# Four-layer transformer trunk alternating sequence mixing and product-key expert layers

A Trainium2 kernel in Tile, and a series of changes to it. Each change is traced through the code, then its result is given.

The kernel keeps a 512-token residual in SBUF, with blocks 1 to 3 parked in DRAM during the expert layers, and runs two mixing layers and two expert layers over it. Operands of the weight matmuls are split into a rounded `hi` part and a `lo` remainder; products collect in PSUM banks of tags "a" and "b". In `peer_body`, blocks 1 to 3 sweep all 128 expert groups with gate products `wh` and `wl`, while block 0 gathers its selected rows by indirect DMA. The `weight` method streams matrices through the rotating tags `raw`, `whi` and `wlo`. Data dependences, slot releases and the issue edges of `issue_after` and `chain` order the engines.

## The inputs

The reference program's inputs, by name, type and shape:

~~~text
x: float32 [1, 512, 1024]
ev_norm_mix: float32 [1, 1024]
ev_w_in: float32 [1, 1024, 2576]
ev_conv_w: float32 [1, 31, 512]
ev_conv_b: float32 [1, 512]
ev_conv_ln_g: float32 [1, 512]
ev_conv_ln_b: float32 [1, 512]
ev_gate_w2: float32 [1, 16, 256]
ev_gate_b: float32 [1, 256]
ev_gla_norm_g: float32 [1, 128]
ev_w_out: float32 [1, 1024, 1024]
od_norm_mix: float32 [1, 1024]
od_w_in: float32 [1, 1024, 3088]
od_fgate_b: float32 [1, 16]
od_q_norm_g: float32 [1, 64]
od_k_norm_g: float32 [1, 64]
od_w_out: float32 [1, 1024, 1024]
ffn_norm: float32 [2, 1024]
peer_wq: float32 [2, 1024, 2048]
peer_keys: float32 [2, 8, 2, 128, 128]
peer_u: float32 [2, 16384, 1024]
peer_v: float32 [2, 16384, 1024]
~~~

## The kernel

This version passes the check below. Parts that the changes do not touch are left out, as marked.

~~~python
import concourse.bass as bass
import concourse.tile as tile
from concourse import mybir
F32 = mybir.dt.float32
F32R = mybir.dt.float32r
BF16 = mybir.dt.bfloat16
I32 = mybir.dt.int32
U32 = mybir.dt.uint32
U8 = mybir.dt.uint8
AF = mybir.ActivationFunctionType
ALU = mybir.AluOpType
AX = mybir.AxisListType
PSUM = bass.MemoryType.PSUM
DRAM = bass.MemoryType.DRAM
P = 128
D = 1024
T = 512
NB = T // P
KD = D // P
EPS = 1e-6
NE1 = 128
SLOTS = 128
HEADS = 8
TOPK = 16
DB = (1, 2, 3)
BLOCKS = (1, 2, 3, 0)
TD = len(DB) * P
TG = 16
NTG = TD // TG
EC = 8
KEEP = 24
ROWS = 5
LAG = 2
AHEAD = 4
WQU = 4
PLAIN = 4
QTAIL = 3
TAIL = 12
SETTLE = 7
NEG = -3.0e38
TILE = {"schedule_with_timeline_sim": True}
class Trunk:
    def __init__(self, tc, A, out):
        self.tc, self.nc, self.A, self.out = tc, tc.nc, A, out
    def split(self, raw, hi, lo, eng=None):
        first = self.nc.scalar.activation(hi, raw, AF.Copy)
        self.last_lo = (eng or self.nc.vector).tensor_tensor(lo, raw, hi.bitcast(F32), op=ALU.subtract)
        return first
    def raw(self, src):
        raw = self.ws.tile([P, D], F32, tag="raw", name="raw", bufs=4)
        self.last_raw = self.nc.sync.dma_start(raw, src)
        return raw
    def weight(self, src, shape=None, eng=None, after=None):
        nc = self.nc
        raw = self.early.pop(0) if self.early else self.raw(src)
        hi = self.ws.tile([P, D], F32R, tag="whi", name="whi", bufs=3)
        lo = self.ws.tile([P, D], F32R, tag="wlo", name="wlo", bufs=3)
        if after:
            with self.tc.issue_after(after.ins):
                self.last_hi = self.split(raw, hi, lo, eng)
        else:
            self.last_hi = self.split(raw, hi, lo, eng)
        if shape:
            a, b = shape
            hi = hi.rearrange("p (a b) -> p a b", a=a)
            lo = lo.rearrange("p (a b) -> p a b", a=a)
        return hi, lo
    def bank(self, shape=None, name="bank"):
        return self.ps.tile(shape or [P, 512], F32, tag="a", name=name, bufs=6)
    def mm3(self, out, lh, ll, rh, rl, first, last):
        mm = self.nc.tensor.matmul
        mm(out, lh, rh, start=first, stop=False)
        mm(out, lh, rl, start=False, stop=False)
        return mm(out, ll, rh, start=False, stop=last)
    def load_gain(self, i):
        self.grow = self.np.tile([P, D], F32, name="grow", bufs=1)
        self.nc.sync.dma_start(self.grow, self.A["gains"][i:i + 1].to_broadcast([P, D]))
    def norm(self, i, blocks=3):
        nc = self.nc
        pool = self.tc.tile_pool(name=f"rms{i}", bufs=1, side="right", reuse_waits="tile")
        rp = pool.__enter__()
        xs = {}
        def scale(b, dst=None):
            ss = self.np.tile([P, 1], F32, name="ss", bufs=NB)
            rs = self.np.tile([P, 1], F32, name="rs", bufs=NB)
            xs[b] = rp.tile([P, D], F32, name="xs", bufs=blocks) if dst is None else dst
            self.last_sq = nc.scalar.activation(xs[b], self.xb[b], AF.Square, accum_out=ss)
            nc.vector.tensor_scalar(ss, ss, 1.0 / D, EPS, op0=ALU.mult, op1=ALU.add)
            nc.gpsimd.tensor_tensor(rs, ss, self.mhalf, op=ALU.pow)
            nc.vector.scalar_tensor_tensor(xs[b], self.xb[b], rs, self.grow, op0=ALU.mult, op1=ALU.mult)
        def flip(b, hT):
            for c in range(2):
                p = self.bank([P, 4, P])
                for k in range(4):
                    kk = (4 * c + k) * P
                    mm = nc.tensor.transpose(p[:, k], xs[b][:, kk:kk + P], self.ident)
                hi, lo = [h[:, 4 * c:4 * c + 4, b * P:(b + 1) * P] for h in hT]
                nc.scalar.activation(hi, p, AF.Copy)
                nc.vector.tensor_tensor(lo, p, hi.bitcast(F32), op=ALU.subtract)
            return mm
        def close():
            pool.__exit__(None, None, None)
            if i + 1 < 4:
                self.load_gain(i + 1)
        return scale, flip, close
    def keep(self):
        self.kept = self.dp.tile([len(DB), P, D], F32, name="kept")
    def chain(self):
        last = []
        def run(f, *args):
            if last:
                with self.tc.issue_after(last.pop().ins):
                    last.append(f(*args))
            else:
                last.append(f(*args))
            return last[0]
        return run
    def new_hT(self):
        hi = self.hp.tile([P, KD, T], F32R, tag="hhi", name="hhi")
        lo = self.hp.tile([P, KD, T], F32R, tag="hlo", name="hlo")
        return hi, lo
    def proj_T(self, src, hT, eng=None, between=None, after=None):
        wh, wl = self.weight(src, (KD, P), eng, after)
        p = self.bank()
        for k in range(KD):
            self.mm3(p, wh[:, k], wl[:, k], hT[0][:, k], hT[1][:, k], k == 0, k == KD - 1)
            if between and k % 2:
                between()
        return p
    def rows(self, hT):
        return [[h[:, k] for k in range(KD)] for h in hT]
    def proj_nat(self, srcs, hT, lead=0, order=range(4), done=None, between=None, eng=None):
        start, rest = self.nat_parts(srcs, hT, lead, order, done, between, eng)
        for b in range(NB if lead else 0):
            start(b)
        return rest()
    def nat_parts(self, srcs, hT, lead=0, order=range(4), done=None, between=None, eng=None):
        acc = [self.bank() for _ in range(NB)]
        def load(kps):
            return [(kp, *self.weight(srcs[kp], (2, 512), eng)) for kp in kps]
        def sweep(ws, blocks):
            for kp, wh, wl in ws:
                for a in range(2):
                    k = 2 * kp + a
                    for b in blocks:
                        s = slice(b * P, (b + 1) * P)
                        mm = self.mm3(acc[b], hT[0][k][:, s], hT[1][k][:, s], wh[:, a], wl[:, a],
                                      kp == order[0] and a == 0, kp == order[-1] and a == 1)
            return mm
        first = load(order[:lead])
        def rest():
            end = 1 if done else 4
            for kp in order[lead:end]:
                sweep(load([kp]), range(NB))
                if between:
                    between()
            if done:
                ws = load(order[end:])
                done([lambda b, w=w: sweep([w], [b]) for w in ws], acc)
            return acc
        return lambda b: sweep(first, [b]), rest
    def small_weight(self, sp, src, n, name):
        nc = self.nc
        raw = sp.tile([P, KD, n], F32, name=name + "r")
        nc.sync.dma_start(raw, src)
        hi = sp.tile([P, KD, n], F32R, name=name + "h")
        lo = sp.tile([P, KD, n], F32R, name=name + "l")
        self.split(raw, hi, lo)
        return hi, lo
    def out_proj(self, w, yT, i, order=range(4), hT=None, between=None, middle=None):
        nc = self.nc
        def add(c, b, acc):
            xa = self.xb[b][:, c * 512:(c + 1) * 512]
            nc.vector.tensor_tensor(xa, xa, acc, op=ALU.add)
        def ends(sweeps, acc):
            run = self.chain()
            def finish(b):
                add(1, b, acc[b])
                if b:
                    nc.sync.dma_start(self.kept[b - 1], self.xb[b])
                    scale(b)
            for b in DB:
                for f in sweeps:
                    run(f, b)
                finish(b)
            for n, f in enumerate(sweeps):
                if hT and n == 0:
                    run(flip, 1, hT)
                    run(flip, 2, hT)
                if hT and n == 2:
                    run(flip, 3, hT)
                run(f, 0)
            finish(0)
            self.run = run
        for b, acc in enumerate(self.proj_nat(w[0], yT, order=order, between=between)):
            add(0, b, acc)
        if middle:
            middle()
        self.keep()
        self.next_norm = scale, flip, _ = self.norm(i)
        self.proj_nat(w[1], yT, order=order, done=ends)
    def log_sigmoid(self, sp, z, shape, dst):
        nc = self.nc
        e = sp.tile(shape, F32, name="ls_e", tag="t2", bufs=self.t2)
        u = sp.tile(shape, F32, name="ls_u", tag="t2", bufs=self.t2)
# ... lines 206 to 209 left out
        l = sp.tile(shape, F32, name="ls_l", tag="t2", bufs=self.t2)
# ... lines 211 to 213 left out
        nc.vector.tensor_tensor(dst, dst, u, op=ALU.add)
    def rsqrt(self, dst, src):
        nc = self.nc
        nc.scalar.activation(dst, src, AF.Ln, bias=self.epsc)
        self.last_exp = nc.scalar.activation(dst, dst, AF.Exp, scale=-0.5)
    def mix_even(self):
        nc, tc, A = self.nc, self.tc, self.A
        hT = self.new_hT()
        self.grow = self.np.tile([P, D], F32, name="grow", bufs=1)
        with tc.tile_pool(name="gain", bufs=1, side="right", reuse_waits="tile") as gp:
            g = gp.tile([1, D], F32, name="g")
            row = gp.tile([1, P], F32, name="row")
# ... lines 226 to 234 left out
        with tc.tile_pool(name="m0c", bufs=1) as sc:
# ... lines 236 to 242 left out
    def mix_even_body(self, hT, sc):
        nc, tc, A = self.nc, self.tc, self.A
        self.t2 = 5
        with tc.tile_pool(name="m0", bufs=1) as sp, tc.tile_pool(name="m0b", bufs=2) as sb:
            cw = sc.tile([P, 4, 31], F32, name="cw")
            nc.sync.dma_start(cw, A["conv_w"])
            ch = sc.tile([P, 3, 4], F32, name="ch")
            nc.sync.dma_start(ch, A["conv_c"])
            gw2 = sc.tile([17, 256], F32, name="gw2")
            nc.sync.dma_start(gw2, A["gate_w"])
            glg = sc.tile([P, 1], F32, name="glg")
            nc.sync.dma_start(glg, A["gla_g"])
            masks = sc.tile([P, 7, T // 2], U8, name="masks")
            wi = A["w_in0"]
            qT = sp.tile([P, 2, T], F32, name="qT")
            kT = sp.tile([P, 2, T], F32, name="kT")
            v = sp.tile([P, NB, 512], F32, name="v")
            la = sp.tile([P, NB, 256], F32, name="la")
            bT = sp.tile([P, 2, T], F32, name="bT")
            upad = sp.tile([P, 4, 30 + T], F32, name="upad")
            y = sp.tile([P, 4, T], F32, name="y")
            sr = sp.tile([P, 4, T], F32, name="sr")
            qe = sp.tile([P, 2, T], F32, name="qe")
            kd = sp.tile([P, 2, T], F32, name="kd")
            eb = sp.tile([P, 2, NB], F32, name="eb")
            kn = sp.tile([P, 2, 3, P], F32, name="kn")
            st = sp.tile([P, 2, 3, P], F32, name="st")
            at = sp.tile([P, 4, NB, P], F32, name="at")
# ... lines 271 to 273 left out
            def pump(n):
                for _ in range(min(n, len(later))):
                    later.pop(0)()
            PEFROM = (31, 31, 20, 0)
            conv = {}
            def taps(i, j0, j1):
                for j in range(j0, j1):
                    u, w = upad[:, i, j:j + T], cw[:, i, j:j + 1]
                    if j >= PEFROM[i]:
                        if j == PEFROM[i]:
                            conv[i] = self.ps.tile([P, T], F32, tag="b", name="pc", bufs=2)
                        dg = sb.tile([P, P], F32, name="dg", bufs=3)
# ... lines 286 to 295 left out
            def glu(i, mid=None):
# ... lines 297 to 300 left out
                sg = sb.tile([P, T], F32, name="sg", tag="t2", bufs=self.t2)
# ... lines 302 to 306 left out
            def ends(i):
                f = sb.tile([P, T], F32, name="f", tag="t2", bufs=self.t2)
                nc.scalar.activation(f, bT[:, i], AF.Exp)
                nc.vector.tensor_copy(eb[:, i], f.rearrange("p (b t) -> p b t", b=NB)[:, :, P - 1])
                nc.gpsimd.tensor_tensor(qe[:, i], qT[:, i], f, op=ALU.mult)
                f2 = sb.tile([P, NB, P], F32, name="f", tag="t2", bufs=self.t2)
                nc.gpsimd.tensor_tensor(f2, b4[:, i, :, P - 1:P].to_broadcast([P, NB, P]), b4[:, i], op=ALU.subtract)
                nc.scalar.activation(f2, f2, AF.Exp)
                nc.gpsimd.tensor_tensor(kd[:, i], kT[:, i], f2.rearrange("p b t -> p (b t)"), op=ALU.mult)
# ... lines 316 to 330 left out
            def diagonal(i):
                p = [self.bank([P, NB, P]) for h in range(2)]
                for b in range(NB):
                    t = slice(b * P, (b + 1) * P)
                    for h in range(2):
                        s = slice(h * 64, (h + 1) * 64)
                        nc.tensor.matmul(p[h][:, b], kT[s, i, t], qT[s, i, t], start=True, stop=True)
                for h in range(2):
                    nc.vector.tensor_tensor(at[:, 2 * i + h], p[h], self.ident[:, None, :].to_broadcast([P, NB, P]),
                                            op=ALU.mult)
            def factors(i, l):
# ... lines 342 to 344 left out
                f = sb.tile([P, T], F32, name="f", tag="t2", bufs=self.t2)
# ... lines 346 to 350 left out
                kf = sb.tile([P, T], F32, name="kf", bufs=3)
                qf = sb.tile([P, T // 2], F32, name="qf", bufs=3)
# ... lines 353 to 356 left out
            def level(i, l):
# ... lines 358 to 360 left out
                if l >= 0:
# ... lines 362 to 370 left out
                    for h in range(2):
                        dst = at[:, 2 * i + h].rearrange("p b t -> p (b t)")
                        dst = dst.rearrange("p (n h m) -> p n h m", h=2, m=m)[:, :, 1]
                        nc.vector.copy_predicated(dst, mk, p[h].rearrange("p (n m) -> p n m", m=m))
            def values(lead=0):
                acc = self.proj_nat(A["w_v0"][0], self.rows(hT), lead, between=lambda: both(1))
                for b in range(NB):
                    nc.scalar.activation(v[:, b], acc[b], AF.Copy)
            gh, gl = self.small_weight(sc, A["w_glr"], 16, "wg")
            glrT = sp.tile([17, T], F32, name="glrT")
            first = nc.vector.memset(glrT, 1.0)
            def gate():
                pg = self.bank([16, 512])
                for k in range(KD):
                    self.mm3(pg, gh[:, k], gl[:, k], hT[0][:, k], hT[1][:, k], k == 0, k == KD - 1)
                nc.vector.tensor_copy(glrT[0:16], pg)
            def exp_set():
                with tc.issue_after(self.last_sigmoid.ins):
                    nc.scalar.preload_act_table_set("natural_log_exp_and_others")
            def decays():
                exp_set()
                for hb in range(2):
                    pz = self.bank([P, 2, 256])
                    for bb in range(2):
                        b = 2 * hb + bb
                        nc.tensor.matmul(pz[:, bb], glrT[:, b * P:(b + 1) * P], gw2, start=True, stop=True)
                    self.log_sigmoid(sb, pz, [P, 2, 256], la[:, 2 * hb:2 * hb + 2])
            def sums(i):
                p = self.bank()
                for b in range(NB):
                    nc.tensor.matmul(p[:, b * P:(b + 1) * P], la[:, b, i * P:(i + 1) * P], self.tri[:, 0:P],
                                     start=True, stop=True)
                nc.scalar.activation(bT[:, i], p, AF.Copy, scale=1.0 / 16.0)
            def qk(i):
                p = self.proj_T(wi[8 + i], hT)
                nc.scalar.activation(qT[:, i], p, AF.Copy, scale=0.125)
                pump(1)
                p = self.proj_T(wi[10 + i], hT)
                nc.scalar.activation(kT[:, i], p, AF.Copy)
                pump(1)
            def load_masks():
                for l in range(7):
                    mf = sb.tile([P, T // 2], F32, name="mf", tag="t2", bufs=self.t2)
                    nc.sync.dma_start(mf, A["masks"][:, l])
                    nc.gpsimd.tensor_copy(masks[:, l], mf)
# ... lines 416 to 436 left out
            def both(n):
                for _ in range(n):
                    if gla:
                        gla.pop(0)()
                    pump(1)
            def gates(i):
                p = self.proj_T(wi[12 + i], hT, between=lambda: both(1))
                nc.scalar.activation(sr[:, i], p, AF.Copy)
                e = sb.tile([P, T], F32, name="sg", tag="t2", bufs=self.t2)
                nc.scalar.activation(e, p, AF.Exp, scale=-1.0)
                nc.scalar.activation(e, e, AF.Ln, bias=1.0)
                nc.scalar.activation(e, e, AF.Exp, scale=-1.0)
                nc.vector.tensor_tensor(sr[:, i], sr[:, i], e, op=ALU.mult)
# ... lines 450 to 457 left out
            def attend(hd):
# ... lines 459 to 467 left out
                sq = sb.tile([P, T], F32, name="sq", tag="t2", bufs=self.t2)
                nc.scalar.activation(sq, po, AF.Square)
                return po, sq
            def finish(hd, p, sq):
                pn = self.ps.tile([P, T], F32, tag="b", name="pn", bufs=2)
                nc.tensor.matmul(pn, self.o128, sq, start=True, stop=True)
                rs = sb.tile([P, T], F32, name="rs", tag="t2", bufs=self.t2)
                self.rsqrt(rs, pn)
                nc.vector.tensor_tensor(rs, p, rs, op=ALU.mult)
                nc.vector.scalar_tensor_tensor(sr[:, hd], rs, glg, sr[:, hd], op0=ALU.mult, op1=ALU.mult)
                return self.split(sr[:, hd], yb[0][:, 4 + hd], yb[1][:, 4 + hd])
            def centre():
                pm = self.bank()
                for i in range(4):
                    nc.tensor.matmul(pm, self.o512, y[:, i], start=(i == 0), stop=(i == 3))
                for i in range(4):
                    nc.vector.tensor_tensor(y[:, i], y[:, i], pm, op=ALU.subtract)
            def scale():
                pq = self.bank()
                for i in range(4):
                    sq = sb.tile([P, T], F32, name="sq", tag="t2", bufs=self.t2)
                    nc.scalar.activation(sq, y[:, i], AF.Square)
                    nc.tensor.matmul(pq, self.o512, sq, start=(i == 0), stop=(i == 3))
                rs = sb.tile([P, T], F32, name="rs", tag="t2", bufs=self.t2)
                self.rsqrt(rs, pq)
                for i in range(4):
                    e = nc.gpsimd if i % 2 else nc.vector
                    e.tensor_tensor(y[:, i], y[:, i], rs, op=ALU.mult)
            centre()
            both(len(gla))
            yb = self.new_hT()
            scale()
            a0 = attend(0)
            a1 = attend(1)
# ... lines 502 to 506 left out
            last = finish(3, *a3)
            with tc.issue_after(last.ins):
                for i in range(4):
                    nc.scalar.activation(y[:, i], y[:, i], AF.Silu, scale=ch[:, 1, i:i + 1], bias=ch[:, 2, i:i + 1])
                    self.split(y[:, i], yb[0][:, i], yb[1][:, i])
            self.out_proj(A["w_out0"], self.rows(yb), 1, (2, 3, 0, 1))
            self.hT = None
    def mix_odd(self):
        nc, tc, A = self.nc, self.tc, self.A
        with tc.issue_after(self.last_gelu.ins), tc.issue_after(self.last_act.ins):
            nc.scalar.preload_act_table_set("natural_log_exp_and_others")
        hT = self.new_hT()
        with tc.tile_pool(name="m1c", bufs=1) as sc:
            start, rest = self.nat_parts(A["w_v1"][0], self.rows(hT), 2, eng=nc.gpsimd)
            scale, flip, close = self.norm(2)
            for b in range(NB):
                scale(b)
                flip(b, hT)
                start(b)
            close()
            self.mix_odd_body(hT, sc, rest)
    def mix_odd_body(self, hT, sc, rest):
        nc, tc, A = self.nc, self.tc, self.A
        self.t2 = 4
        with tc.tile_pool(name="m1", bufs=1) as sp:
            pool = tc.tile_pool(name="m1b", bufs=2)
            sb = pool.__enter__()
            qkg = sc.tile([P, 2], F32, name="qkg")
            nc.sync.dma_start(qkg, A["qk_g"])
            nc.vector.tensor_scalar(qkg[:, 0:1], qkg[:, 0:1], 0.125, None, op0=ALU.mult)
            fb = sc.tile([16, 1], F32, name="fb")
            nc.sync.dma_start(fb, A["fgate_b"])
            nmask = sc.tile([P, P], BF16, name="nmask")
            nmf = sc.tile([P, P], F32, name="nmf")
            nc.sync.dma_start(nmf, A["negmask"])
            nc.vector.tensor_copy(nmask, nmf)
            idb = sc.tile([P, P], BF16, name="idb")
            nc.vector.tensor_copy(idb, self.ident)
            v = sp.tile([P, NB, D], F32, name="v")
            def vproj(c, acc):
                for b in range(NB):
                    nc.scalar.activation(v[:, b, c * 512:(c + 1) * 512], acc[b], AF.Copy)
            fh, fl = self.small_weight(sc, A["w_fz"], 16, "wf")
            pf = self.bank([16, T])
            for k in range(KD):
                self.mm3(pf, fh[:, k], fl[:, k], hT[0][:, k], hT[1][:, k], k == 0, k == KD - 1)
            vproj(0, rest())
            fz = sb.tile([16, T], F32, name="fz", tag="t2", bufs=self.t2)
            nc.vector.tensor_scalar(fz, pf, fb, None, op0=ALU.add)
            self.log_sigmoid(sb, fz, [16, T], fz)
            lfn = sp.tile([P, NB, 16], F32, name="lfn")
            cT = sp.tile([16, 2, T], F32, name="cT")
            def sums_in():
                pl = self.bank([P, NB, 16])
                for b in range(NB):
                    nc.tensor.transpose(pl[:, b], fz[:, b * P:(b + 1) * P], self.ident[0:16, 0:16])
                nc.vector.tensor_copy(lfn, pl)
            def sums_out():
                pc = self.bank([16, T])
                for b in range(NB):
                    nc.tensor.matmul(pc[:, b * P:], lfn[:, b], self.tri[:, 0:T - b * P], start=(b == 0),
                                     stop=(b == NB - 1), skip_group_check=True)
                nc.vector.tensor_copy(cT[:, 0], pc)
                nc.vector.tensor_scalar(cT[:, 1], pc, -1.0, None, op0=ALU.mult)
            wi = A["w_in1"]
            oT = sp.tile([P, KD, T], F32R, name="ohi"), sp.tile([P, KD, T], F32R, name="olo")
            aug, PT, po = {}, {}, {}
            qk = [[sp.tile([66, 2, T], F32, name=f"{x}a{j}") for j in range(2)] for x in "qk"]
# ... lines 575 to 578 left out
            def project(hp, w, between=None):
                p = self.proj_T(wi[8 * w + hp], hT, between=between)
                sq = sb.tile([P, T], F32, name="sq", tag="t2", bufs=self.t2)
                nc.scalar.activation(sq, p, AF.Square)
                squares[hp, w] = p, sq
            def normalise(hp, w):
# ... lines 585 to 587 left out
                rs = sb.tile([P, T], F32, name="rs", tag="t2", bufs=self.t2)
# ... lines 589 to 597 left out
            def logits(u):
# ... lines 599 to 604 left out
                nm = sb.tile([P, 1], F32, name="nm", bufs=4)
                nc.vector.tensor_reduce(nm, pS[:, 0:n], axis=AX.X, op=ALU.max, negate=True)
                e = sb.tile([P, T], F32, name="pr", bufs=4)
                den = sb.tile([P, 1], F32, name="den", bufs=4)
# ... lines 609 to 612 left out
            def flip(u):
                hp, h, i = u
                if i == 0:
                    PT[hp, h] = sb.tile([P, NB, T], F32, name="PT")
                n = (i + 1) * P
                e = pr.pop(u)
                pT = self.bank([P, NB, P])
                for kb in range(i + 1):
                    nc.tensor.transpose(pT[:, kb], e[:, kb * P:(kb + 1) * P], self.ident)
                dst = PT[hp, h][:, 0:i + 1, i * P:n]
                if i == 3:
                    nc.scalar.activation(dst, pT[:, 0:i + 1], AF.Copy)
                else:
                    nc.vector.tensor_copy(dst, pT[:, 0:i + 1])
            def values(hp, h):
                if h == 0:
                    po[hp] = self.ps.tile([P, T], F32, tag="b", name="po", bufs=2)
# ... lines 630 to 639 left out
            AHEAD = 3
            at = iter(range(len(units) + AHEAD + 1))
            def unit():
                n = next(at, None)
                if n is None:
                    return
                if n < len(units):
                    logits(units[n])
                if 0 <= n - AHEAD < len(units):
                    flip(units[n - AHEAD])
                if n - AHEAD - 1 >= 0 and units[n - AHEAD - 1][2] == NB - 1:
                    values(*units[n - AHEAD - 1][:2])
# ... lines 652 to 665 left out
    def open_x(self):
        self.xp = self.tc.tile_pool(name=f"x{self.nx}", bufs=1, side="right")
        self.nx += 1
        x = self.xp.__enter__().tile([P, NB - 1, D], F32, name="x")
        self.xb = [self.x0] + [x[:, b] for b in range(NB - 1)]
    def close_x(self):
        self.xp.__exit__(None, None, None)
    def peer(self, L):
        nc, tc, A = self.nc, self.tc, self.A
        with tc.tile_pool(name=f"ph{L}", bufs=1) as hp0:
            h0 = hp0.tile([P, D], F32, name="h0")
# ... lines 677 to 687 left out
            def last():
                self.run(flip, 0, hT)
                close()
                self.close_x()
            with tc.tile_pool(name=f"pe{L}", bufs=1) as sp, tc.tile_pool(name=f"pb{L}", bufs=2) as sb:
                self.peer_body(L, hT, h0, last, sp, sb)
    def topk(self, sb, s, n, v, i):
        nc = self.nc
        nc.vector.max(v[:, 0:8], s)
        nc.vector.max_index(i[:, 0:8], v[:, 0:8], s)
        t = sb.tile([P, n], F32, name="tk", tag=f"tk{n}")
        nc.vector.match_replace(t, v[:, 0:8], s, NEG)
        nc.vector.max(v[:, 8:16], t)
        nc.vector.max_index(i[:, 8:16], v[:, 8:16], t)
    def route(self, sb, s, E, SC, hd):
        nc = self.nc
        n = NB
        v1 = sb.tile([P, n, 2, TOPK], F32, name="v1")
        i1 = sb.tile([P, n, 2, TOPK], U32, name="i1")
# ... lines 707 to 709 left out
        cand = sb.tile([P, n, 64], F32, name="cand")
# ... lines 711 to 715 left out
        j = sb.tile([P, n, TOPK], U32, name="j")
        for b in range(n):
            self.topk(sb, cand[:, b], 64, SC[:, b, hd], j[:, b])
        dx = sb.tile([P, 2, n, TOPK], BF16, name="dx")
# ... lines 720 to 722 left out
        jf = sb.tile([P, n, TOPK], F32, name="jf")
        nc.vector.tensor_copy(jf, j)
        pl = sb.tile([P, 2, n, TOPK], BF16, name="pl")
        nc.vector.tensor_copy(pl[:, 0], jf)
        bits = sb.tile([P, 3, n, TOPK], U32, name="bits")
        j2 = sb.tile([P, 3, n, TOPK], F32, name="j2")
# ... lines 729 to 733 left out
        oh = sb.tile([P, 2 * n, TOPK * TOPK], BF16, name="oh")
# ... lines 735 to 747 left out
    def gates(self, sb, SC):
# ... lines 749 to 751 left out
        d = sb.tile([P, NB * HEADS], F32, name="gd")
# ... lines 753 to 758 left out
    def peer_body(self, L, hT, h0, last, sp, sb):
# ... lines 760 to 764 left out
        G = self.dp.tile([NTG, P, NE1 * TG], F32, name="G")
        aside = self.dp.tile([NE1 - KEEP, P, TD], F32, name="aside")
        E = sp.tile([P, 2, NB, HEADS, TOPK], F32, name="E")
        S = sp.tile([P, NB, HEADS, TOPK], F32, name="S")
        ids = sp.tile([P, SLOTS], I32, name="ids")
        idf = sp.tile([P, SLOTS], F32, name="idf")
        dots = sp.tile([P, SLOTS], F32, name="dots")
        sT = [sp.tile([P, 4, P], F32, name=f"sT{b}") for b in range(nd)]
        kept = [sp.tile([P, TD], F32, name=f"act{e}") for e in range(KEEP)]
        def pump(q, n):
            done = []
            for _ in range(min(int(n), len(q))):
                f, args = q.pop(0)
                done.append(f(*args))
            return [f for f in done if f]
        def u_step(e, eng=None):
# ... lines 781 to 783 left out
            else:
                p = self.ps.tile([P, TD], F32, tag="b", name="pu", bufs=2)
# ... lines 786 to 789 left out
            a = sb.tile([P, TD], F32, name="xact", bufs=3) if put_by else kept[e - (NE1 - KEEP)]
# ... lines 791 to 794 left out
        def g_u(s):
            r = gp.tile([P, D], F32, name="gr", tag="gat")
            nc.gpsimd.indirect_dma_start(out=r, out_offset=None, in_=uN,
                                         in_offset=bass.IndirectOffsetOnAxis(ap=ids[:, s:s + 1], axis=0))
            return lambda: nc.vector.tensor_tensor_reduce(r, r, h0, 1.0, 0.0, ALU.mult, ALU.add,
                                                          accum_out=dots[:, s:s + 1])
        def g_w():
            self.last_gelu = nc.scalar.activation(dots, dots, AF.Gelu)
            nc.vector.tensor_tensor(dots, dots, S[:, 0].rearrange("p h k -> p (h k)"), op=ALU.mult)
        def g_v(s):
            r = gp.tile([P, D], F32, name="gr", tag="gat")
            nc.gpsimd.indirect_dma_start(out=r, out_offset=None, in_=vF,
                                         in_offset=bass.IndirectOffsetOnAxis(ap=ids[:, s:s + 1], axis=0))
            return lambda: nc.vector.scalar_tensor_tensor(self.x0, r, dots[:, s:s + 1], self.x0,
                                                          op0=ALU.mult, op1=ALU.add)
        def g_end():
            gpool.__exit__(None, None, None)
            self.open_x()
            for b in range(nd):
                nc.sync.dma_start(self.xb[DB[b]], self.kept[b])
        def flip(b):
            p = self.bank([P, 3, P])
            for j, t in enumerate((E[:, 0, DB[b]], E[:, 1, DB[b]], S[:, DB[b]])):
                nc.tensor.transpose(p[:, j], t.rearrange("p h k -> p (h k)"), self.ident)
            nc.scalar.activation(sT[b][:, 0:3], p, AF.Copy)
            nc.scalar.activation(sT[b][:, 3], p[:, 2], AF.Copy, scale=-1.0)
        def gate4(ub, b, tg, g):
            t0 = tg * TG + 4 * g
            if g == 0:
                self.big = ub.tile([P, NE1, TG], F32, name="big", bufs=2)
            a2 = ub.tile([P, 4, P], F32, name="a2", bufs=3)
            a1 = ub.tile([P, 4, P], F32, name="a1", bufs=3)
# ... lines 827 to 835 left out
            def multiply():
                p = self.bank([P, 4, P])
                for t in range(4):
                    nc.tensor.matmul(p[:, t], a2[:, t], a1[:, t], start=True, stop=True)
                nc.scalar.activation(big[:, :, g * 4:g * 4 + 4].rearrange("p e t -> p t e"), p, AF.Copy)
                if g == TG // 4 - 1:
                    nc.sync.dma_start(G[b * (P // TG) + tg], big.rearrange("p e t -> p (e t)"))
# ... lines 843 to 846 left out
        gpool = tc.tile_pool(name=f"pg{L}", bufs=ROWS, side="right")
        gp = gpool.__enter__()
        with tc.tile_pool(name=f"pr{L}", bufs=2, reuse_waits="tile") as rb:
            for hd in range(HEADS):
                qT = []
                for w in range(2):
                    p = self.proj_T(A["wq"][L, 2 * hd + w], hT, nc.gpsimd if w and hd else None,
                                    after=None if hd else self.last_sq)
                    q = rb.tile([P, T], F32, name="q", bufs=5)
                    nc.scalar.activation(q, p, AF.Copy)
                    qT.append(q)
                kt = rb.tile([P, 2, P], F32, name="kt")
                nc.sync.dma_start(kt, A["keysT"][L, hd])
                sd = rb.tile([P, NB, 256], F32, name="sd")
                for b in range(NB):
                    p = self.bank([P, 2, P])
                    for w in range(2):
                        nc.tensor.matmul(p[:, w], qT[w][:, b * P:(b + 1) * P], kt[:, w], start=True, stop=True)
                    nc.scalar.activation(sd[:, b], p.rearrange("p a b -> p (a b)"), AF.Copy)
                self.route(rb, sd, E, S, hd)
                for i in range(WQU - (hd == 0)):
                    lo, mm = u_step(nu, nc.gpsimd if nu > 12 and nu % 2 else None)
                    nu += 1
            self.gates(rb, S)
        nc.vector.tensor_scalar(idf, E[:, 0, 0].rearrange("p h k -> p (h k)"), float(NE1),
                                float(L * NE1 * P), op0=ALU.mult, op1=ALU.add)
        nc.vector.tensor_tensor(ids, idf, E[:, 1, 0].rearrange("p h k -> p (h k)"), op=ALU.add)
        order = [*range(NE1 - KEEP, NE1), *range(NE1 - KEEP)]
        gcs, ats = {}, {}
        def fetch(n):
            m = n + AHEAD
            if m % EC == 0 and m < NE1:
                e = order[m]
                gcs[m] = vb.tile([P, NTG, EC * TG], F32, name="gc")
                with tc.issue_after(self.last_raw.ins):
                    nc.sync.dma_start(gcs[m], G[:, :, e * TG:(e + EC) * TG].rearrange("g p n -> p g n"))
            if 0 <= n < NE1 and (e := order[n]) < NE1 - KEEP and n % 2 == 0:
                ats[n] = vb.tile([P, 2, TD], F32, name="at", bufs=3)
                with tc.issue_after(self.last_raw.ins):
                    nc.sync.dma_start(ats[n], aside[e:e + 2].rearrange("e p t -> p e t"))
        def prepare(n):
            e, r = order[n], n % EC
            a = kept[e - (NE1 - KEEP)] if e >= NE1 - KEEP else ats[n - n % 2][:, n % 2]
            lo0 = self.last_lo
            vh, vl = self.weight(vN[e], (2, 512))
            lo, hi = self.last_lo, self.last_hi
            w = gcs[n - r][:, :, r * TG:(r + 1) * TG]
            with tc.issue_after(lo0.ins):
                nc.vector.tensor_tensor(w, w, a.rearrange("p (g t) -> p g t", t=TG), op=ALU.mult)
            wh = vb.tile([P, TD], F32R, name="wh", bufs=3)
            wl = vb.tile([P, TD], F32R, name="wl", bufs=3)
            with tc.issue_after(hi.ins):
                self.split(w, *[t.rearrange("p (g t) -> p g t", t=TG) for t in (wh, wl)])
            return lo, (n, vh, vl, wh, wl)
        ready = []
        groups = [(b, tg) for b in range(nd) for tg in range(P // TG)]
        gathers = [(g_u, (s,)) for s in range(SLOTS)]
        first = nu + PLAIN
        ng, nq = 4 * len(groups) / (NE1 - TAIL - first), len(gathers) / (NE1 - LAG - QTAIL - nu)
        cg = cq = 0.0
        products, rows = [], [[] for _ in range(LAG)]
        upool = tc.tile_pool(name=f"pu{L}", bufs=2, reuse_waits="tile")
        vpool = tc.tile_pool(name=f"pv{L}", bufs=2, reuse_waits="tile")
        ub, vb = upool.__enter__(), None
        gates = [(gate4, (ub, b, tg, g)) for b, tg in groups for g in range(TG // 4)]
        while nu < NE1:
            if vb and nu == NE1 - 1:
                ready.append(prepare(0))
            lo, mm = u_step(nu)
            nu += 1
            with tc.issue_after(mm.ins):
                for f in products:
                    f()
                if nu == first:
                    for b in range(nd):
                        flip(b)
            products = []
            if nu >= first:
                cg += ng
                products = pump(gates, cg)
                cg -= int(cg)
            if not (gates or products or vb):
                upool.__exit__(None, None, None)
                vb = vpool.__enter__()
                opened = nu
            if vb and nu == opened + SETTLE:
                for n in range(-AHEAD, AHEAD):
                    fetch(n)
            with tc.issue_after(lo.ins):
                for f in rows.pop(0):
                    f()
            cq += nq
            rows.append(pump(gathers, cq))
            cq -= int(cq)
        assert vb and not (gates or products or gathers or any(rows))
        ready.append(prepare(1))
        g_w()
        acc = [[self.bank(name="acc") for _ in range(2)] for _ in range(nd)]
        def v_sweep(tiles, b):
            s = slice(b * P, (b + 1) * P)
            for n, vh, vl, wh, wl in tiles:
                for wt, vt in ((wh, vh), (wh, vl), (wl, vh)):
                    for c in range(2):
                        nc.tensor.matmul(acc[b][c], wt[:, s], vt[:, c], start=(n == 0 and wt is wh and vt is vh),
                                         stop=(n == NE1 - 1 and wt is wl))
        gathers = [(g_v, (s,)) for s in range(SLOTS)]
        nq, cq, done, tail = len(gathers) / (NE1 - 10), 0.0, False, []
        rows = [[] for _ in range(LAG)]
        for n in range(NE1):
            fetch(n + AHEAD)
            lo, tile = ready.pop(0) if ready else prepare(n)
            tail.append(tile)
            if n < NE1 - 3:
                for b in range(nd):
                    v_sweep(tail, b)
                tail.clear()
            with tc.issue_after(lo.ins):
                for f in rows.pop(0):
                    f()
            cq += nq
            rows.append(pump(gathers, cq))
            cq -= int(cq)
            if not gathers and not any(rows) and not done:
                done = True
                g_end()
        vpool.__exit__(None, None, None)
        assert done
        for b in range(nd):
            v_sweep(tail, b)
            for c in range(2):
                xa = self.xb[DB[b]][:, c * 512:(c + 1) * 512]
                nc.vector.tensor_tensor(xa, xa, acc[b][c], op=ALU.add)
    def build(self, stop=4, first=0):
        nc, tc, A = self.nc, self.tc, self.A
        with tc.tile_pool(name="const", bufs=1) as cp, tc.tile_pool(name="ws", bufs=1) as self.ws, \
                tc.tile_pool(name="hp", bufs=1) as self.hp, tc.tile_pool(name="np", bufs=1) as self.np, \
                tc.tile_pool(name="dp", bufs=2, space=DRAM) as self.dp, \
                tc.tile_pool(name="ps", bufs=1, space=PSUM) as self.ps:
            self.nx = 0
            self.x0 = cp.tile([P, D], F32, name="x0")
            self.open_x()
            cst = cp.tile([P, 5 * P + T], F32, name="cst")
            nc.sync.dma_start(self.x0, A["x"][0:P])
            nc.sync.dma_start(cst[:, 0:P], A["consts"][:, 0:P])
            self.ident, self.iota, self.o512, self.o128, self.b64 = [cst[:, i * P:(i + 1) * P] for i in range(5)]
            self.tri = cst[:, 5 * P:]
            self.orow = A["consts"][0:1, 5 * P:]
            sc = cp.tile([P, 2], F32, name="sc")
            self.last_gelu = self.last_act = nc.vector.memset(sc[:, 0:1], -0.5)
            nc.vector.memset(sc[:, 1:2], EPS)
            self.mhalf, self.epsc = sc[:, 0:1], sc[:, 1:2]
            self.steps = cp.tile([P, 2, TOPK, TOPK], BF16, name="steps")
            self.stf = cp.tile([P, 2, TOPK], F32, name="stf")
            self.cst, self.early = cst, []
            for i, f in enumerate((self.mix_even, lambda: self.peer(0), self.mix_odd, lambda: self.peer(1))):
                if first <= i < stop:
                    f()
            for b in range(NB):
                nc.sync.dma_start(self.out[b * P:(b + 1) * P], self.xb[b])
            self.close_x()
def layouts(np, **a):
    c = np.ascontiguousarray
    a = {k: np.asarray(v) for k, v in a.items()}
    def stat(w):
        n = w.shape[1] // P
        return c(w.reshape(KD, P, n, P).transpose(2, 1, 0, 3).reshape(n, P, D))
    def mov(w):
        n = w.shape[1] // 512
        return c(w.reshape(4, 2, P, n, 512).transpose(3, 0, 2, 1, 4).reshape(n, 4, P, D))
    def col(g):
        return c(g.reshape(-1, P).T)
# ... lines 1018 to 1044 left out
    d["consts"] = c(np.concatenate([
        np.eye(P, dtype=f), np.tile(i.astype(f), (P, 1)), np.full((P, P), 1 / 512, f), np.full((P, P), 1 / 128, f),
        same.astype(f) / f(64), (i[:, None] <= i[None, :]).astype(f), np.ones((P, T - P), f)], 1))
    d["steps"] = np.tile(np.array([[0, 16, 24, 32, 40, 44, 48, 52, *range(56, 64)], [*range(TOPK)]], f), (P, 1, 1))
    d["negmask"] = np.where(i[None, :] > i[:, None], f(-1e30), f(0)).astype(f)
    ms = []
    for l in range(7):
# ... lines 1052 to 1054 left out
        ms.append(np.tile(ok[:, (i // m) % 2 == 1], (1, NB)))
    d["masks"] = c(np.stack(ms, 1).astype(f))
    return d
def build(tc, stop=4, first=0, **aps):
    out = aps.pop("out")
    aps["v"] = aps["vF"].rearrange("(l e p) d -> l e p d", l=2, e=NE1)
    Trunk(tc, aps, out).build(stop, first)
def kernel(**inputs):
# ... lines 1063 to 1067 left out
    aps = {n: nc.dram_tensor(f"in_{n}_dram", a.shape, mybir.dt.from_np(a.dtype), kind="ExternalInput").ap()
           for n, a in arrays.items()}
    aps["out"] = nc.dram_tensor("out_0_dram", (T, D), F32, kind="ExternalOutput").ap()
# ... lines 1071 to 1075 left out
~~~

## The check

Each version is built for the chip and then run in the instruction-level simulator with its race detector on. The run must end, and the outputs must be finite and agree with the reference within bounds. A version can fail by a data race (a PSUM bank conflict among them), a semaphore race, a deadlock, NaN or inf, wrong values, a read of memory that it has not written, or a refusal by the build. The simulator fills memory that was never written with NaN and refuses most reads of bytes that still belong to an earlier tile. Tile gives a tile its slot at its first write; tiles of one tag take their slots in the order in which the code first writes them, while other ready work may be reordered; a deadlock over slots is found when the kernel is built.

## Change 1, to the kernel above

This one passes the check and is taken as given; a later change starts from it.

~~~diff
--- before.py
+++ after.py
@@ -50,11 +50,14 @@
         raw = self.ws.tile([P, D], F32, tag="raw", name="raw", bufs=4)
         self.last_raw = self.nc.sync.dma_start(raw, src)
         return raw
-    def weight(self, src, shape=None, eng=None, after=None):
+    def weight(self, src, shape=None, eng=None, after=None, pool=None):
         nc = self.nc
         raw = self.early.pop(0) if self.early else self.raw(src)
-        hi = self.ws.tile([P, D], F32R, tag="whi", name="whi", bufs=3)
-        lo = self.ws.tile([P, D], F32R, tag="wlo", name="wlo", bufs=3)
+        if pool:
+            hi, lo = [pool.tile([P, D], F32R, name=x) for x in ("vhi", "vlo")]
+        else:
+            hi = self.ws.tile([P, D], F32R, tag="whi", name="whi", bufs=3)
+            lo = self.ws.tile([P, D], F32R, tag="wlo", name="wlo", bufs=3)
         if after:
             with self.tc.issue_after(after.ins):
                 self.last_hi = self.split(raw, hi, lo, eng)
~~~

## Change 2, on top of change 1

~~~diff
--- before.py
+++ after.py
@@ -91,9 +91,9 @@
             nc.vector.tensor_scalar(ss, ss, 1.0 / D, EPS, op0=ALU.mult, op1=ALU.add)
             nc.gpsimd.tensor_tensor(rs, ss, self.mhalf, op=ALU.pow)
             nc.vector.scalar_tensor_tensor(xs[b], self.xb[b], rs, self.grow, op0=ALU.mult, op1=ALU.mult)
-        def flip(b, hT):
+        def flip(b, hT, other=False):
             for c in range(2):
-                p = self.bank([P, 4, P])
+                p = self.ps.tile([P, 4, P], F32, tag="b", name="fl", bufs=2) if other else self.bank([P, 4, P])
                 for k in range(4):
                     kk = (4 * c + k) * P
                     mm = nc.tensor.transpose(p[:, k], xs[b][:, kk:kk + P], self.ident)
@@ -137,20 +137,22 @@
         for b in range(NB if lead else 0):
             start(b)
         return rest()
-    def nat_parts(self, srcs, hT, lead=0, order=range(4), done=None, between=None, eng=None):
-        acc = [self.bank() for _ in range(NB)]
-        def load(kps):
-            return [(kp, *self.weight(srcs[kp], (2, 512), eng)) for kp in kps]
+    def nat_parts(self, srcs, hT, lead=0, order=range(4), done=None, between=None, eng=None, pool=None):
+        acc = []
+        def load(kps, pool=None):
+            return [(kp, *self.weight(srcs[kp], (2, 512), None if pool else eng, pool=pool)) for kp in kps]
         def sweep(ws, blocks):
             for kp, wh, wl in ws:
                 for a in range(2):
                     k = 2 * kp + a
                     for b in blocks:
+                        if b == len(acc):
+                            acc.append(self.bank())
                         s = slice(b * P, (b + 1) * P)
                         mm = self.mm3(acc[b], hT[0][k][:, s], hT[1][k][:, s], wh[:, a], wl[:, a],
                                       kp == order[0] and a == 0, kp == order[-1] and a == 1)
             return mm
-        first = load(order[:lead])
+        first = load(order[:lead], pool)
         def rest():
             end = 1 if done else 4
             for kp in order[lead:end]:
@@ -514,19 +516,23 @@
                     self.split(y[:, i], yb[0][:, i], yb[1][:, i])
             self.out_proj(A["w_out0"], self.rows(yb), 1, (2, 3, 0, 1))
             self.hT = None
-    def mix_odd(self):
+    def odd_begin(self):
         nc, tc, A = self.nc, self.tc, self.A
         with tc.issue_after(self.last_gelu.ins), tc.issue_after(self.last_act.ins):
             nc.scalar.preload_act_table_set("natural_log_exp_and_others")
         hT = self.new_hT()
-        with tc.tile_pool(name="m1c", bufs=1) as sc:
-            start, rest = self.nat_parts(A["w_v1"][0], self.rows(hT), 2, eng=nc.gpsimd)
-            scale, flip, close = self.norm(2)
-            for b in range(NB):
-                scale(b)
-                flip(b, hT)
-                start(b)
-            close()
+        norm = self.norm(2, NB)
+        pool = tc.tile_pool(name="lead", bufs=2, side="right", reuse_waits="tile")
+        start, rest = self.nat_parts(A["w_v1"][0], self.rows(hT), 2, eng=nc.gpsimd, pool=pool.__enter__())
+        def close():
+            pool.__exit__(None, None, None)
+            norm[2]()
+        self.odd = hT, rest, close
+        return hT, norm, start
+    def mix_odd(self):
+        hT, rest, close = self.odd
+        close()
+        with self.tc.tile_pool(name="m1c", bufs=1) as sc:
             self.mix_odd_body(hT, sc, rest)
     def mix_odd_body(self, hT, sc, rest):
         nc, tc, A = self.nc, self.tc, self.A
@@ -896,8 +902,8 @@
             w = gcs[n - r][:, :, r * TG:(r + 1) * TG]
             with tc.issue_after(lo0.ins):
                 nc.vector.tensor_tensor(w, w, a.rearrange("p (g t) -> p g t", t=TG), op=ALU.mult)
-            wh = vb.tile([P, TD], F32R, name="wh", bufs=3)
-            wl = vb.tile([P, TD], F32R, name="wl", bufs=3)
+            wh = wb.tile([P, TD], F32R, name="wh")
+            wl = wb.tile([P, TD], F32R, name="wl")
             with tc.issue_after(hi.ins):
                 self.split(w, *[t.rearrange("p (g t) -> p g t", t=TG) for t in (wh, wl)])
             return lo, (n, vh, vl, wh, wl)
@@ -909,6 +915,7 @@
         cg = cq = 0.0
         products, rows = [], [[] for _ in range(LAG)]
         upool = tc.tile_pool(name=f"pu{L}", bufs=2, reuse_waits="tile")
+        wpool = tc.tile_pool(name=f"pw{L}", bufs=3, reuse_waits="tile")
         vpool = tc.tile_pool(name=f"pv{L}", bufs=2, reuse_waits="tile")
         ub, vb = upool.__enter__(), None
         gates = [(gate4, (ub, b, tg, g)) for b, tg in groups for g in range(TG // 4)]
@@ -930,7 +937,7 @@
                 cg -= int(cg)
             if not (gates or products or vb):
                 upool.__exit__(None, None, None)
-                vb = vpool.__enter__()
+                wb, vb = wpool.__enter__(), vpool.__enter__()
                 opened = nu
             if vb and nu == opened + SETTLE:
                 for n in range(-AHEAD, AHEAD):
@@ -950,8 +957,9 @@
             for n, vh, vl, wh, wl in tiles:
                 for wt, vt in ((wh, vh), (wh, vl), (wl, vh)):
                     for c in range(2):
-                        nc.tensor.matmul(acc[b][c], wt[:, s], vt[:, c], start=(n == 0 and wt is wh and vt is vh),
-                                         stop=(n == NE1 - 1 and wt is wl))
+                        mm = nc.tensor.matmul(acc[b][c], wt[:, s], vt[:, c], start=(n == 0 and wt is wh and vt is vh),
+                                              stop=(n == NE1 - 1 and wt is wl))
+            return mm
         gathers = [(g_v, (s,)) for s in range(SLOTS)]
         nq, cq, done, tail = len(gathers) / (NE1 - 10), 0.0, False, []
         rows = [[] for _ in range(LAG)]
@@ -974,11 +982,25 @@
                 g_end()
         vpool.__exit__(None, None, None)
         assert done
+        if L == 0:
+            hN, (scale, put, _), start = self.odd_begin()
+            scale(0)
+        run = self.chain()
         for b in range(nd):
-            v_sweep(tail, b)
+            run(v_sweep, tail, b)
             for c in range(2):
                 xa = self.xb[DB[b]][:, c * 512:(c + 1) * 512]
                 nc.vector.tensor_tensor(xa, xa, acc[b][c], op=ALU.add)
+            if L == 0:
+                scale(DB[b])
+                if b == 1:
+                    run(put, 0, hN, True)
+        if L == 0:
+            for b in DB:
+                run(put, b, hN, True)
+                run(start, b - 1)
+            run(start, NB - 1)
+        wpool.__exit__(None, None, None)
     def build(self, stop=4, first=0):
         nc, tc, A = self.nc, self.tc, self.A
         with tc.tile_pool(name="const", bufs=1) as cp, tc.tile_pool(name="ws", bufs=1) as self.ws, \
~~~

The change starts the third layer's norm, transposes and first value products at the end of `peer(0)`, with `wh` and `wl` in `wpool` and leading weights in `lead`. Two things are to be checked: whether the "a" banks that `start` takes are freed by adds preceding it in the chain, and whether the `rms2` and `lead` tiles get space without waiting on a later `v_sweep`.

In `sweep`, `if b == len(acc):` takes a bank at a block's first product, and `run` issues `start(0)` to `start(3)` in that order. Tag "a" has six banks, all held by `acc[b][c]`, and each add into `xa` frees one. `run(put, b, hN, True)` for block 1 reads `xs[1]`, so both adds of `acc[0]` precede it and two banks are free for `start(0)`. Blocks 2 and 3 bring the count to four and then six, against four taken. `put` itself draws on tag "b".

`rms2` holds four 4 KiB `xs` tiles and `lead` four 4 KiB weights. With 12 KiB of `x` and the 9 KiB of `wpool`, which stays open, that is 53 KiB. Earlier `wpool`, `vpool` and the 20 KiB of gathered rows were live together in 62 KiB, so `wh` and `wl` need not be covered. The reused bytes held `gc`, `at` and gathered rows, last read in `prepare` and `g_v`. No `v_sweep` reads them, so `xs[0]` is written, `put` of block 0 runs, and the last sweep follows.

Verdict: it passes the check.

Result: the version passed the check.

## Change 3, on top of change 2

~~~diff
--- before.py
+++ after.py
@@ -1,3 +1,4 @@
+from contextlib import nullcontext
 import concourse.bass as bass
 import concourse.tile as tile
 from concourse import mybir
@@ -90,7 +91,8 @@
             self.last_sq = nc.scalar.activation(xs[b], self.xb[b], AF.Square, accum_out=ss)
             nc.vector.tensor_scalar(ss, ss, 1.0 / D, EPS, op0=ALU.mult, op1=ALU.add)
             nc.gpsimd.tensor_tensor(rs, ss, self.mhalf, op=ALU.pow)
-            nc.vector.scalar_tensor_tensor(xs[b], self.xb[b], rs, self.grow, op0=ALU.mult, op1=ALU.mult)
+            self.last_xs = nc.vector.scalar_tensor_tensor(xs[b], self.xb[b], rs, self.grow, op0=ALU.mult,
+                                                          op1=ALU.mult)
         def flip(b, hT, other=False):
             for c in range(2):
                 p = self.ps.tile([P, 4, P], F32, tag="b", name="fl", bufs=2) if other else self.bank([P, 4, P])
@@ -98,7 +100,7 @@
                     kk = (4 * c + k) * P
                     mm = nc.tensor.transpose(p[:, k], xs[b][:, kk:kk + P], self.ident)
                 hi, lo = [h[:, 4 * c:4 * c + 4, b * P:(b + 1) * P] for h in hT]
-                nc.scalar.activation(hi, p, AF.Copy)
+                self.last_put = nc.scalar.activation(hi, p, AF.Copy)
                 nc.vector.tensor_tensor(lo, p, hi.bitcast(F32), op=ALU.subtract)
             return mm
         def close():
@@ -152,7 +154,7 @@
                         mm = self.mm3(acc[b], hT[0][k][:, s], hT[1][k][:, s], wh[:, a], wl[:, a],
                                       kp == order[0] and a == 0, kp == order[-1] and a == 1)
             return mm
-        first = load(order[:lead], pool)
+        first = load(order[:lead])
         def rest():
             end = 1 if done else 4
             for kp in order[lead:end]:
@@ -984,13 +986,15 @@
         assert done
         if L == 0:
             hN, (scale, put, _), start = self.odd_begin()
-            scale(0)
+            with tc.issue_after(self.last_lo.ins):
+                scale(0)
         run = self.chain()
         for b in range(nd):
             run(v_sweep, tail, b)
             for c in range(2):
                 xa = self.xb[DB[b]][:, c * 512:(c + 1) * 512]
-                nc.vector.tensor_tensor(xa, xa, acc[b][c], op=ALU.add)
+                with tc.issue_after(self.last_xs.ins) if L == 0 else nullcontext():
+                    nc.vector.tensor_tensor(xa, xa, acc[b][c], op=ALU.add)
             if L == 0:
                 scale(DB[b])
                 if b == 1:
~~~

The change adds order edges around `scale(0)` and the residual adds, and loads the two leading value weights into the `ws` tags `whi` and `wlo` rather than `lead`. Two things are to be checked: whether `whi` and `wlo` slots come free for both weights before the chain needs `xs[0]`, and whether the `last_lo` edge, now with `eng=nc.gpsimd`, orders `scale(0)` without a cycle.

`first = load(order[:lead])` leaves `pool` at None, so both leading weights ask for `whi` and `wlo`, three slots each. The loop sweeps only while `n < NE1 - 3`, so `tail` keeps n = 125, 126 and 127, whose `vh` and `vl` fill all three slots of both tags. Each `v_sweep(tail, b)` reads all three tiles, so no slot is released before the sweep of b = 2.

`load` now keeps `nc.gpsimd` as `eng`, so `last_lo` is the second leading weight's subtract on that engine. The edge binds the one `nc.gpsimd` instruction of `scale(0)`, the `pow` that writes `rs`. `xs[0]` reads `rs`, `run(put, 0, hN, True)` transposes `xs[0]`, and `run` puts sweep 2 behind that.

The circle closes: the leading `whi` needs a slot from sweep 2, sweep 2 needs `put`, `put` needs `xs[0]`, `xs[0]` needs `rs`, `rs` needs `last_lo`, and `last_lo` reads a leading `whi`. The two leading weights keep two of the four `raw` slots, and `grow` stays held by this norm.

Verdict: it deadlocks.

Result: the version deadlocked.

~~~text
DeadlockException: Deadlock detected!
Tile grow_14651 (needed by I-14652, InstDMACopy from kernel.py::81) is waiting for a slot of tag 'grow' (without tag= or offset=, a tile's tag is its name) of pool 'np' (bufs=1); all of that tag's slots are held by grow_2108.
Tile whi_14439 (needed by I-14441, InstActivation from kernel.py::47) is waiting for a slot of tag 'whi' (without tag= or offset=, a tile's tag is its name) of pool 'ws' (bufs=3); all of that tag's slots are held by whi_14396, whi_14407, whi_14418.
Tile raw_14798 (needed by I-14799, InstDMACopy from kernel.py::52) is waiting for a slot of tag 'raw' (without tag= or offset=, a tile's tag is its name) of pool 'ws' (bufs=4); all of that tag's slots are held by raw_14437, raw_14443, raw_14705, raw_14735.
[cut]
~~~

## Change 4, on top of change 2

~~~diff
--- before.py
+++ after.py
@@ -1,3 +1,4 @@
+from contextlib import nullcontext
 import concourse.bass as bass
 import concourse.tile as tile
 from concourse import mybir
@@ -90,7 +91,8 @@
             self.last_sq = nc.scalar.activation(xs[b], self.xb[b], AF.Square, accum_out=ss)
             nc.vector.tensor_scalar(ss, ss, 1.0 / D, EPS, op0=ALU.mult, op1=ALU.add)
             nc.gpsimd.tensor_tensor(rs, ss, self.mhalf, op=ALU.pow)
-            nc.vector.scalar_tensor_tensor(xs[b], self.xb[b], rs, self.grow, op0=ALU.mult, op1=ALU.mult)
+            self.last_xs = nc.vector.scalar_tensor_tensor(xs[b], self.xb[b], rs, self.grow, op0=ALU.mult,
+                                                          op1=ALU.mult)
         def flip(b, hT, other=False):
             for c in range(2):
                 p = self.ps.tile([P, 4, P], F32, tag="b", name="fl", bufs=2) if other else self.bank([P, 4, P])
@@ -98,7 +100,7 @@
                     kk = (4 * c + k) * P
                     mm = nc.tensor.transpose(p[:, k], xs[b][:, kk:kk + P], self.ident)
                 hi, lo = [h[:, 4 * c:4 * c + 4, b * P:(b + 1) * P] for h in hT]
-                nc.scalar.activation(hi, p, AF.Copy)
+                self.last_put = nc.scalar.activation(hi, p, AF.Copy)
                 nc.vector.tensor_tensor(lo, p, hi.bitcast(F32), op=ALU.subtract)
             return mm
         def close():
@@ -156,7 +158,9 @@
         def rest():
             end = 1 if done else 4
             for kp in order[lead:end]:
-                sweep(load([kp]), range(NB))
+                with self.tc.issue_after(self.last_put.ins) if pool else nullcontext():
+                    ws = load([kp])
+                sweep(ws, range(NB))
                 if between:
                     between()
             if done:
@@ -902,8 +906,8 @@
             w = gcs[n - r][:, :, r * TG:(r + 1) * TG]
             with tc.issue_after(lo0.ins):
                 nc.vector.tensor_tensor(w, w, a.rearrange("p (g t) -> p g t", t=TG), op=ALU.mult)
-            wh = wb.tile([P, TD], F32R, name="wh")
-            wl = wb.tile([P, TD], F32R, name="wl")
+            wh = vb.tile([P, TD], F32R, name="wh", bufs=3)
+            wl = vb.tile([P, TD], F32R, name="wl", bufs=3)
             with tc.issue_after(hi.ins):
                 self.split(w, *[t.rearrange("p (g t) -> p g t", t=TG) for t in (wh, wl)])
             return lo, (n, vh, vl, wh, wl)
@@ -984,13 +988,15 @@
         assert done
         if L == 0:
             hN, (scale, put, _), start = self.odd_begin()
-            scale(0)
+            with tc.issue_after(self.last_lo.ins):
+                scale(0)
         run = self.chain()
         for b in range(nd):
             run(v_sweep, tail, b)
             for c in range(2):
                 xa = self.xb[DB[b]][:, c * 512:(c + 1) * 512]
-                nc.vector.tensor_tensor(xa, xa, acc[b][c], op=ALU.add)
+                with tc.issue_after(self.last_xs.ins) if L == 0 else nullcontext():
+                    nc.vector.tensor_tensor(xa, xa, acc[b][c], op=ALU.add)
             if L == 0:
                 scale(DB[b])
                 if b == 1:
~~~

The change moves `wh` and `wl` back into `vb`, keeps `wpool` open without tiles, and adds order edges on `last_lo`, `last_xs` and `last_put`. Two things are to be checked: whether no tile opened by `odd_begin` needs `vpool` bytes that a `v_sweep` queued behind `put` of block 0 still reads, and whether the edges from `last_lo` through `scale(0)` to the adds stay acyclic.

`wpool` is entered but no tile comes from it, so it takes no bytes; `wh` and `wl` are again 9 of the 42 KiB of `vpool`, first taken after `gc` and before the first `at`. Printed tiles below `vpool` sum to over 143 KiB, so it ends at 185 KiB or higher, and its bytes above `gc` start above 167. Of about 208 KiB usable, by the Trainium skill's page "SBUF — State Buffer", `x` takes the top 12, `rms2` the 16 from 180 to 196 and `lead` the 16 from 164 to 180. The leading weights lie on `wh` and `wl` of n = 125 to 127, and `reuse_waits="tile"` makes their first writes there wait for the last reader, `v_sweep(tail, 2)`. `run` puts that sweep after `run(put, 0, hN, True)`, which transposes `xs[0]`, and the `last_lo` edge puts the write of `xs[0]` behind the second leading weight's subtract. Bytes, `last_lo`, `xs[0]`, `put`, sweep 2, bytes: no step can go first.

The added edges run one way: `last_lo` on `nc.vector`, `xs[0]`, the adds of b = 0, `xs[1]`, and so on. They form no cycle alone; with the shared bytes the `last_lo` edge closes this one. With sweep 2 stuck, `scale(3)` keeps the one `grow` slot. The `hi` copies in `rest` wait for `last_put`, so its two raws and the two leading ones hold all four `raw` slots.

Verdict: it deadlocks.

Result: the version deadlocked.

~~~text
DeadlockException: Deadlock detected!
Tile grow_14651 (needed by I-14652, InstDMACopy from kernel.py::81) is waiting for a slot of tag 'grow' (without tag= or offset=, a tile's tag is its name) of pool 'np' (bufs=1); all of that tag's slots are held by grow_2108.
Tile raw_14798 (needed by I-14799, InstDMACopy from kernel.py::52) is waiting for a slot of tag 'raw' (without tag= or offset=, a tile's tag is its name) of pool 'ws' (bufs=4); all of that tag's slots are held by raw_14437, raw_14443, raw_14705, raw_14735.
If the tiles on a line above must be live at the same time, raise bufs= for their tag or give some of them another tag.
  line 1102, in kernel: with tile.TileContext(nc, **TILE) as tc:
~~~
